# A change to a kernel

A Trainium2 kernel in raw Bass. Each change is traced through the code before it is run; then its result is given, and at the end why.

## The inputs

From the reference program:

~~~python
D_MODEL = 1024
BATCH = 1
SEQ = 256
DEPTH = 1
DEC_BATCH = 1
DEC_SEQ = 2048
PAST_LEN = 128
N_ATTN_HEADS = 4
QK_DIM = 64
V_DIM = 2 * QK_DIM
ATTN_WIDTH = N_ATTN_HEADS * V_DIM
QK_WIDTH = N_ATTN_HEADS * 2 * QK_DIM
N_FOURIER_GROUPS = 4
FOURIER_GROUP_DIM = 128
FOURIER_WIDTH = N_FOURIER_GROUPS * FOURIER_GROUP_DIM
MIX_WIDTH = ATTN_WIDTH + FOURIER_WIDTH
IN_WIDTH = 2 * QK_WIDTH + ATTN_WIDTH + FOURIER_WIDTH
D_FF = -(-8 * D_MODEL // (3 * 256)) * 256
ROPE_THETA = 10000.0
Q_BLOCK = 128
LN_EPS = 1e-5
ALPHA = (2 * DEPTH) ** 0.25
BETA = (8 * DEPTH) ** -0.25
N_MOD = 6
kernel_name = 'hymba_fnet_diffattn_deepnorm_encoder'
_drawn_inputs = setup_inputs
def setup_inputs(seed: int = 0) -> dict:
    key = jax.random.key(seed)
    ks = jax.random.split(key, 24)
    nrm = lambda k, shape, s: jax.random.normal(k, shape, jnp.float32) * s
    w_in = nrm(ks[4], (DEPTH, D_MODEL, IN_WIDTH), D_MODEL ** -0.5)
    v_scale = jnp.concatenate([jnp.ones((2 * QK_WIDTH,), jnp.float32),
                               jnp.full((ATTN_WIDTH,), BETA, jnp.float32),
                               jnp.ones((FOURIER_WIDTH,), jnp.float32)])
    w_in = w_in * v_scale
    return {
        'x_prompt': nrm(ks[0], (BATCH, SEQ, D_MODEL), 1.0),
        'x_sample': nrm(ks[1], (DEC_BATCH, DEC_SEQ, D_MODEL), 1.0),
        'c_prompt': nrm(ks[2], (BATCH, D_MODEL), 1.0),
        'c_sample': nrm(ks[3], (DEC_BATCH, D_MODEL), 1.0),
        'w_ada': nrm(ks[5], (DEPTH, D_MODEL, N_MOD * D_MODEL), 0.1 * D_MODEL ** -0.5),
        'b_ada': nrm(ks[6], (DEPTH, N_MOD * D_MODEL), 0.01),
        'w_in': w_in,
        'lambda_q1': nrm(ks[7], (DEPTH, QK_DIM), 0.1),
        'lambda_k1': nrm(ks[8], (DEPTH, QK_DIM), 0.1),
        'lambda_q2': nrm(ks[9], (DEPTH, QK_DIM), 0.1),
        'lambda_k2': nrm(ks[10], (DEPTH, QK_DIM), 0.1),
        'subln_g': 1.0 + nrm(ks[11], (DEPTH, V_DIM), 0.02),
        'w_fourier': nrm(ks[12], (DEPTH, N_FOURIER_GROUPS, FOURIER_GROUP_DIM, FOURIER_GROUP_DIM), FOURIER_GROUP_DIM ** -0.5),
        'w_out': nrm(ks[13], (DEPTH, MIX_WIDTH, D_MODEL), BETA * MIX_WIDTH ** -0.5),
        'ln1_g': 1.0 + nrm(ks[14], (DEPTH, D_MODEL), 0.02),
        'ln1_b': nrm(ks[15], (DEPTH, D_MODEL), 0.02),
        'w_gate': nrm(ks[16], (DEPTH, D_MODEL, D_FF), BETA * D_MODEL ** -0.5),
        'w_up': nrm(ks[17], (DEPTH, D_MODEL, D_FF), BETA * D_MODEL ** -0.5),
        'w_down': nrm(ks[18], (DEPTH, D_FF, D_MODEL), BETA * D_FF ** -0.5),
        'ln2_g': 1.0 + nrm(ks[19], (DEPTH, D_MODEL), 0.02),
        'ln2_b': nrm(ks[20], (DEPTH, D_MODEL), 0.02),
    }
def setup_inputs(seed=0):
    import zlib
    import numpy as np
    out = dict(_drawn_inputs(seed))
    spreads = {}
    factors = {'lambda_q1': 31.712,
     'lambda_k1': 49.64,
     'lambda_q2': 24.467,
     'lambda_k2': 38.392,
     'subln_g': 61.69,
     'ln1_g': 23.651,
     'ln1_b': 23.459,
     'ln2_g': 23.545,
     'ln2_b': 24.214,
     'w_gate': 4.852,
     'w_up': 4.733,
     'w_down': 4.731}
    for name, (base, spread) in spreads.items():
        noise = np.random.default_rng([zlib.crc32(name.encode()), seed]).standard_normal(out[name].shape)
        drawn = base * np.exp(spread * noise) if base else spread * noise
        out[name] = __import__('jax').numpy.asarray(drawn.astype(out[name].dtype))
    for name, factor in factors.items():
        out[name] = (out[name] * factor).astype(out[name].dtype)
    return out
~~~

## The kernel

This version passes the check below. Parts that the changes do not touch are left out, as marked.

~~~python
from contextlib import ExitStack
import math
import concourse.bass as bass
from concourse import mybir
F32 = mybir.dt.float32
F32R = mybir.dt.float32r
ALU = mybir.AluOpType
ACT = mybir.ActivationFunctionType
AX_X = mybir.AxisListType.X
P = 128
D = 1024
KD = D // P
PROMPT, SAMPLE = 256, 2048
PT, ST = PROMPT // P, SAMPLE // P
NT = PT + ST
HEADS, QK, MAPS = 4, 64, 2
# ... lines 17 to 20 left out
FT = FF // P
EPS = 1e-5
# ... lines 23 to 25 left out
BLOCK_TILES = 6
# ... lines 27 to 36 left out
    def sem(self, name):
        self.sems.append(self.nc.alloc_semaphore(f"{self.tag}_{name}"))
        return self.sems[-1]
# ... lines 40 to 68 left out
def project(nc, keep, x, cT, w_ada, b_ada, lam_in, mod_rows, w_in, w_hi, rope, qs_d, ks_d, v_d, up_d, fold_d, b0_d, mid_d, q_landed, k_first, stored):
    with ExitStack() as ctx:
# ... lines 71 to 77 left out
        stats, mv = s.sb("stats", [P, 2, 2, 6]), s.sb("mv", [P, 2, 4])
# ... lines 79 to 103 left out
        cols = qk_tp[:, 0, 0, 0:4 * KD].rearrange("p (n r) -> p n r", r=2)
# ... lines 105 to 113 left out
        var_done, rstd_done, xn_done, tp_done = s.sem("var_done"), s.sem("rstd_done"), s.sem("xn_done"), s.sem("tp_done")
# ... lines 115 to 130 left out
        ORDER = list(range(PT, NT)) + list(range(PT))
# ... lines 132 to 141 left out
        def _(sp):
# ... lines 143 to 156 left out
            def load_attention():
                sp.wait_ge(qk_stored, 64 * ST)
                sp.wait_ge(chunk_done[0], NT)
                for i in range(4):
                    for part in range(2):
                        at = 4 * (i // 2) + i % 2 * 2
# ... lines 163 to 167 left out
            def store_qk(t):
                sp.wait_ge(qklo_done, t + 1)
                cols = slice(ORDER[t] * P, (ORDER[t] + 1) * P)
# ... lines 171 to 187 left out
            def piece(n):
# ... lines 189 to 194 left out
                k, at = w_in_piece(n)
# ... lines 196 to 253 left out
        def _(act):
# ... lines 255 to 264 left out
            def split_w(n):
                k, at = w_in_piece(n)
# ... lines 267 to 300 left out
                nc.gpsimd.tensor_tensor(mv[:, t % 2, 3:4], mv[:, t % 2, 2:3], keep["minus_half"][:], ALU.pow).then_inc(rstd_done, 1)
# ... lines 302 to 352 left out
        def _(pe):
# ... lines 354 to 362 left out
            def products(c, k, slot):
                cols = slice(c * 512, (c + 1) * 512)
# ... lines 365 to 436 left out
        def _(dve):
            half = QK // 2
# ... lines 439 to 502 left out
            def take_sums(n):
                dve.wait_ge(sums_done, n + 1)
                at = slice(4 * (n % 2), 4 * (n % 2) + 4)
# ... lines 506 to 510 left out
            def split_w(n):
                k, at = w_in_piece(n)
# ... lines 513 to 515 left out
            def add_bias():
                for n in range(NCH):
# ... lines 518 to 521 left out
                    at = rows[:, n * 512:(n + 1) * 512]
# ... lines 523 to 613 left out
def ring_order():
    place = {}
    for N in range(LAST_STEP):
        C = N - 2
# ... lines 618 to 629 left out
def load_queries(sp, w_hi, qs_d, m, landed):
    head, pair = divmod(m, ST // 2)
    cols = slice(PROMPT + pair * 2 * P, PROMPT + (pair + 1) * 2 * P)
    for form in range(2):
        for part in range(2):
            rows = slice((part ^ form) * QK, (part ^ form) * QK + QK)
            i = 4 * (m % 2) + 2 * form
            sp.dma_start(w_hi[rows, i:i + MAPS, 512:768].bitcast(F32),
                         qs_d[head, part].rearrange("m c t -> c m t")[:, :, cols]).then_inc(landed[m % 2], 16)
def attention(nc, keep, w_hi, q_landed, k_first, left, qs_d, ks_d, v_d, att_d, ahead, up_d, tab_p, w_f, chan):
    with ExitStack() as ctx:
        s = Scope(nc, ctx, "att")
        SC = QK ** -0.5
        HALF = ST // 2 * P
# ... lines 644 to 655 left out
        total = s.sb("total", [P, 2, MAPS, 4])
# ... lines 657 to 683 left out
        bound_done, var_done, zs_done = s.sem("bound_done"), s.sem("var_done"), s.sem("zs_done")
# ... lines 685 to 702 left out
        def _(sp):
# ... lines 704 to 735 left out
            for N in range(LAST_STEP + 1):
# ... lines 737 to 753 left out
                for m in quads_with(lambda m: turned_in(m) + 3, N):
                    sp.wait_ge(*split_of(m))
                    for part, tile in ((0, f_hi), (1, f_lo)):
# ... lines 757 to 761 left out
                        else:
                            head, quarter = divmod(m, ST // 4)
                            cols = slice(PROMPT + quarter * 512, PROMPT + (quarter + 1) * 512)
                            sp.dma_start(att_d[part, head][:, cols], src).then_inc(stored[m % 2], 16)
# ... lines 766 to 769 left out
        def _(pe):
            def scores(N, mp, h):
# ... lines 772 to 774 left out
                if is_prompt(N):
                    if N == SAMPLE_STEPS and mp == 0:
                        pe.wait_ge(p_landed, 16 * 12)
                    for i in range(2):
                        head = 2 * (N - SAMPLE_STEPS) + i
                        for t in range(PT):
                            tokens = slice(t * P, (t + 1) * P)
                            dst = sc[:, x % 3, (2 * i + t) * PROMPT:(2 * i + t + 1) * PROMPT]
                            nc.tensor.matmul(dst, q_p(0, mp, head)[:, tokens], k_p[:, mp, head, :], start=True, stop=False)
                            m = nc.tensor.matmul(dst, q_p(1, mp, head)[:, tokens], k_p[:, mp, head, :], start=False, stop=True)
                else:
# ... lines 786 to 793 left out
                    for c in range(2):
                        dst = sc[:, x % 3, c * 512:(c + 1) * 512]
# ... lines 796 to 834 left out
            for N in range(LAST_STEP):
                C = N - 2
# ... lines 837 to 851 left out
        def _(act):
            def take(key):
                act.wait_ge(ring_full, place[key] + 1)
            def store_weights(C, item):
# ... lines 856 to 859 left out
                if is_prompt(C):
                    dst = w_p[:, m % 2, 2 * item:2 * item + 2, :].rearrange("p k (t q) -> p t k q", t=PT)
                    src = ring[:].rearrange("p (t k) q -> p t k q", t=PT)
                else:
                    dst = w[:, m % 2, 4 * item:4 * item + 4, C % 4 * P:(C % 4 + 1) * P]
                    src = ring[:]
                nc.scalar.activation(dst, src, ACT.Copy).then_inc(ring_read, 1)
            def exponential(N, mp, h):
# ... lines 868 to 873 left out
                if is_prompt(N):
                    act.wait_ge(bound_done, quad_of(N) - 1)
                    for i in range(4):
                        cols = slice(i * PROMPT, (i + 1) * PROMPT)
# ... lines 878 to 883 left out
            for N in range(LAST_STEP):
                C = N - 2
# ... lines 886 to 907 left out
        def _(pool):
            pool.wait_ge(ready, 1)
            def bounds(m):
                pool.wait_ge(ratio_done, last_of(m) + 1)
                if m >= 4:
                    pool.wait_ge(var_done, m - 3)
# ... lines 914 to 920 left out
            def squares(m):
                pool.wait_ge(ring_read, place["y", m] + 1)
                if m:
                    pool.wait_ge(var_done, m)
                nc.gpsimd.tensor_tensor(y2[:], y[:, m % 2], y[:, m % 2], ALU.mult).then_inc(y2_done, 1)
            def rescale(m):
                slot = m % 2
                pool.wait_ge(var_done, m + 1)
# ... lines 929 to 956 left out
        def _(dve):
# ... lines 958 to 975 left out
            def ratios(B):
                slot, m = B % 2, quad_of(B)
                dve.wait_ge(exp_done, half_place(B, 1, halves_of(B) - 1) + 1)
                if is_prompt(B):
                    nc.vector.reciprocal(ratio[:, slot, 4:8], total[:, m % 2, 1, :])
                    dve.drain()
                    nc.vector.scalar_tensor_tensor(ratio[:, slot, 0:4], ratio[:, slot, 4:8], keep["neg_lam"][:, 0:1],
                                                   total[:, m % 2, 0, :], ALU.mult, ALU.mult).then_inc(ratio_done, 1)
# ... lines 984 to 994 left out
            def weigh(B, half):
# ... lines 996 to 1002 left out
                m.then_inc((w_done, w2_done)[half], 1)
            def variance(m):
# ... lines 1005 to 1019 left out
                nc.vector.tensor_scalar(var[:, slot], var[:, slot], 1e-30, None, ALU.max).then_inc(var_done, 1)
# ... lines 1021 to 1051 left out
FFN_ORDER = list(range(PT, NT)) + list(range(PT))
# ... lines 1053 to 1062 left out
def fourier_to_end(nc, keep, ahead, x, fold_d, b0_d, mid_d, up_d, tab_p, tab_s, signs, att_d, w_out, mod_rows, ln1_g, ln1_b, x1_d, h7_d,
                   total_d, w_gu, w_dn, ln2_g, ln2_b, y):
    with ExitStack() as ctx:
# ... lines 1066 to 1103 left out
        bank = s.ps("bank", [P, 8, 512])
# ... lines 1105 to 1131 left out
        BLOCKS, TILES, PARTS = NT // BLOCK_TILES, BLOCK_TILES, FT // 2
        PAIRS = TILES // 2
        HALF = PAIRS * P
        BANKS = 2 * TILES
        CHUNKS7 = OPERANDS * PAIRS
        RINGS = (6, 8, 8)
        DOWN_ORDER = (0, 2, 1, 3, 4, 5)
# ... lines 1139 to 1147 left out
        norm_g, norm_b = plain[:, 0:D], plain[:, D:2 * D]
# ... lines 1149 to 1152 left out
        total = cut_plain(10240, D, "j", j=TILES)
        gate2 = x1_n
        dn_raw = ahead[:].rearrange("p (i h) c -> p i (h c)", i=2)
        stats = s.sb("stats", [P, 2, 6])
        mv = s.sb("mv", [P, TILES, 6])
        gu = bank[:, 2:6, :]
# ... lines 1159 to 1162 left out
        dnhi_done, dnlo_done = s.sem("dnhi_done"), s.sem("dnlo_done")
# ... lines 1164 to 1166 left out
        bank_read = [s.sem(f"bank{i}_read") for i in range(4)]
        mult_done, ahi_done, alo_done = s.sem("mult_done"), s.sem("ahi_done"), s.sem("alo_done")
        dn_done, added = s.sem("dn_done"), s.sem("added")
        row2_landed = s.sem("row2_landed")
        x1_landed = [s.sem("x1_landed0"), s.sem("x1_landed1")]
        gated, summed = s.sem("gated"), s.sem("summed")
        var_done, rstd_done, normed = s.sem("var_done"), s.sem("rstd_done"), s.sem("normed")
        scaled, y_done = s.sem("scaled"), s.sem("y_done")
# ... lines 1175 to 1186 stand in the diff
            return io[:, i, :] if place_of(F) == "io" else raw[:, i, :, :].rearrange("p h c -> p (h c)")
        def raw_block(F, i, h):
            return raw_rows(F, i)[:, h * 512:(h + 1) * 512]
        def raw_ready(F):
            sem = {"io": io_landed, "raw": raw_landed}[place_of(F)]
            return sem, 32 * sum(place_of(f) == place_of(F) for f in range(F + 1))
# ... lines 1193 to 1201 left out
        def norms_late(b, part):
            return b > 0 and 2 <= part < 2 + TILES
        def late_place(b, part):
            return TILES * (b - 1) + part - 2
        LAST = NT - TILES
        END = PARTS * BLOCKS - 1
        def a_of(G):
            return (last_a_hi, last_a_lo) if G == END else (a_hi, a_lo)
        def dn_of(G):
            return (last_dn_hi, last_dn_lo) if G == END else (dn_hi, dn_lo)
        def last_gate(n, half):
            return gate2[:, half * 512:(half + 1) * 512] if n < TILES - PT else (both, less)[half]
        def gated_dn(n):
            return raw[:, n % 4, :, :].rearrange("p h c -> p (h c)") if n % 4 < 2 else dn_raw[:, n % 4 - 2, :]
# ... lines 1216 to 1241 left out
        def _(sp):
# ... lines 1243 to 1267 left out
            def store_operand(t, j, src, done):
                pos = (t - PT) % NT
                dst = h7_d[pos // BLOCK_TILES, j, pos % BLOCK_TILES // 2].rearrange("p (k q) -> p k q", q=P)
                sp.dma_start(dst, src).then_inc(done, 16)
# ... lines 1272 to 1301 left out
            def down_weights(part, G):
# ... lines 1303 to 1307 left out
                else:
                    sp.wait_ge(dnlo_done, 2 * G)
                for i in range(2):
                    sp.dma_start(dn_raw[:, i, :], w_dn.rearrange("t p (i c) -> t i p c", i=2)[part][i]).then_inc(dnraw_landed[i], 16)
            def hidden(b, j, q):
# ... lines 1313 to 1315 left out
                elif c == 0 and b == 0:
                    sp.wait_ge(mlo_done, PT + 12)
                    sp.wait_ge(wlo_done, OPERANDS)
                elif c == 4 and b == 0:
                    sp.wait_ge(mlo_done, NT)
                elif c == 0 and b > 1:
                    sp.wait_ge(late_stored, 16 * TILES * (b - 1))
                elif c == 4 and b:
                    sp.wait_ge(dnlo_done, 2 * PARTS * b)
                sp.dma_start(h_in(b, c), h7_d[b, j, q]).then_inc(h_ready(b, c)[0], 16)
            def store_total(b, pos):
                j = DOWN_ORDER[pos]
                sp.wait_ge(added, BANKS * (PARTS * (b + 1) - 1) + 2 * pos + 2)
                sp.dma_start(total_d[b, j], total[:, j, :]).then_inc(total_stored[j], 16)
            def load_late(b, part):
                if late_place(b, part):
                    sp.wait_ge(late_stored, 16 * late_place(b, part))
                sp.dma_start(io[:, 0, :], x1_d[FFN_ORDER[late_place(b, part)]]).then_inc(late_landed, 16)
                sp.dma_start(io[:, 1, :], total_d[b - 1, part - 2]).then_inc(late_landed, 16)
            def store_late(b, part):
                sp.wait_ge(y_done, late_place(b, part) + 1)
                sp.dma_start(y[FFN_ORDER[late_place(b, part)]], io[:, 1, :]).then_inc(late_stored, 16)
            def residual(n):
                if n >= 2:
                    sp.wait_ge(summed, NT - TILES + n - 1)
# ... lines 1341 to 1352 stand in the diff
            sp.dma_start(across_raw, signs[0:1, :]).then_inc(small_landed, 16)
            for i in range(2, CHUNKS):
                load_chunk(i)
                if i % 2 and i // 2 - 1 < KD:
                    load_wo(i // 2 - 1)
                if i == 8:
# ... lines 1359 to 1371 left out
            for r in range(NT - 1):
# ... lines 1373 to 1381 left out
                if r == 15:
                    operands_stored(PT + TILES)
# ... lines 1384 to 1406 left out
            def rows_of_the_norm():
                sp.dma_start(gate2, mod_rows[1:2, G2 * D:(G2 + 1) * D].to_broadcast([P, D])).then_inc(row2_landed, 16)
                operands_stored(NT)
                sp.dma_start(norm_g, ln2_g.to_broadcast([P, D])).then_inc(row2_landed, 16)
                sp.dma_start(norm_b, ln2_b.to_broadcast([P, D])).then_inc(row2_landed, 16)
                for i in range(2):
                    sp.wait_ge(x1_stored[i], 16 * NT // 2)
            def step(b, part, G):
# ... lines 1415 to 1432 left out
                if closes(part) and not is_last(b, part):
# ... lines 1434 to 1437 left out
                    for pos in range(TILES):
# ... lines 1439 to 1443 left out
            residual(2)
            residual(3)
            sp.wait_ge(wlo_done, OPERANDS * 2 * PARTS * BLOCKS)
            for half in range(2):
                at = G2 * D + half * 512
# ... lines 1449 to 1456 stand in the diff
            def split_chunk(i):
                if i:
                    act.wait_ge(tab_landed[i % 3], 16 * (i // 3 + (i % 3 > 0)))
                if i >= 2:
                    act.wait_ge(chunk_used, i - 1)
# ... lines 1462 to 1470 left out
            def split_sums(part):
# ... lines 1472 to 1474 left out
                for g in range(GROUPS):
                    nc.scalar.activation(sum_hi[:, g, :], bank[:, first_bank(part) + g, :], ACT.Copy).then_inc(shi_done, 1)
            def take_direct(part):
                for g in range(GROUPS):
# ... lines 1479 to 1481 left out
                    nc.scalar.activation(direct[:, g, :], bank[:, first_bank(part) + g, :], ACT.Copy).then_inc(direct_done, 1)
# ... lines 1483 to 1500 left out
            def moments1(t):
                rows, at = x1[:, t % 2, :], mv1[:, 1, t % 2, :]
# ... lines 1503 to 1512 left out
                nc.scalar.activation(x1_n, rows, ACT.Square, bias=at[:, 4:5], accum_out=at[:, 1:2]).then_inc(var2_done, 1)
# ... lines 1514 to 1541 left out
            def split_down(G, i):
# ... lines 1543 to 1545 left out
                elif G:
                    act.wait_ge(dn_done, BANKS * G)
                nc.scalar.activation(dn_of(G)[0][:, i, :], dn_raw[:, i, :], ACT.Copy).then_inc(dnhi_done, 1)
            def copy_first(F, dst):
                act.wait_ge(prod_done, OPERANDS * F + 1)
                nc.scalar.activation(dst, gu[:, 0, 0:HALF], ACT.Copy).then_inc(x_done, 1)
            def first_of_gate(G):
                if G:
                    act.wait_ge(alo_done, 4 * G - 3)
# ... lines 1555 to 1557 left out
            def silu(G, i, c):
                bank, reads = {(0, 0): (3, 2 * G + 1), (1, 0): (0, 2 * G + 1), (1, 1): (1, 4 * G + 2), (0, 1): (2, 4 * G + 2)}[i, c]
                act.wait_ge(bank_read[bank], reads)
                nc.scalar.activation(sil[:, i, c, :], sil[:, i, c, :], ACT.Silu).then_inc(silu_done, 1)
            def split_a(G, n):
# ... lines 1563 to 1566 left out
                elif n == 0 and G:
                    act.wait_ge(dn_done, BANKS * G)
                nc.scalar.activation(a_of(G)[0][:, i, c, :], sil[:, i, c, :], ACT.Copy).then_inc(ahi_done, 1)
            def normalise(N, tile, at):
                act.wait_ge(rstd_done, N + 1)
                nc.scalar.activation(tile, tile, ACT.Identity, bias=at[:, 5:6], scale=at[:, 3:4]).then_inc(normed, 1)
            for i in range(CHUNKS):
                split_chunk(i)
                if i == 0:
                    act.wait_ge(chan_done, 1)
                    for tr in range(2):
                        nc.scalar.activation(chan_hi[:, tr, :], bank[:, 4 + tr, :], ACT.Copy).then_inc(chi_done, 1)
                if i == 1:
# ... lines 1580 to 1583 left out
                    nc.scalar.activation(mid_hi[:], bank[:, 6, 0:2 * GROUPS].rearrange("p (g c) -> p g c", c=2), ACT.Copy).then_inc(midhi_done, 1)
# ... lines 1585 to 1587 left out
                if i == last_chunk(PROMPT_SET) + 4:
                    for g in range(GROUPS):
                        act.wait_ge(mixed, g + 1)
                        nc.scalar.activation(f_p[:, g, :], bank[:, g, 0:PROMPT], ACT.Copy).then_inc(fp_done, 1)
# ... lines 1592 to 1681 left out
            def moments(n):
                tile, at = total[:, DOWN_ORDER[n], :], mv[:, n, :]
                act.drain()
                act.wait_ge(complete, n + 1)
                nc.scalar.activation(other, tile, ACT.Copy, accum_out=at[:, 0:1])
                act.drain()
                nc.scalar.activation(at[:, 4:5], at[:, 0:1], ACT.Copy, scale=-1.0 / D)
# ... lines 1689 to 1699 stand in the diff
                pool.wait_ge(tabhi_done, i + 1)
                nc.gpsimd.tensor_tensor(tab_lo[:, i % 2, :], tab_raw[i % 3], tab_hi[:, i % 2, :].bitcast(F32),
                                        ALU.subtract).then_inc(tablo_done, 1)
            def split_wo(k):
                pool.wait_ge(wo_hi_done, k + 1)
# ... lines 1705 to 1710 left out
            def rstd1(t):
                pool.wait_ge(var1_done, t + 1)
                nc.gpsimd.tensor_tensor(mv1[:, 0, t % 2, 3:4], mv1[:, 0, t % 2, 2:3], keep["minus_half"][:],
                                        ALU.pow).then_inc(rstd1_done, 1)
            def rstd2(t):
                pool.wait_ge(var2_done, t + 1)
                nc.gpsimd.tensor_scalar(mv1[:, 1, t % 2, 2:3], mv1[:, 1, t % 2, 1:2], 1.0 / D, EPS, ALU.mult, ALU.add)
                pool.drain()
                nc.gpsimd.tensor_tensor(mv1[:, 1, t % 2, 3:4], mv1[:, 1, t % 2, 2:3], keep["minus_half"][:], ALU.pow)
# ... lines 1720 to 1736 left out
            def split_h(b, j):
                for q in range(PAIRS):
# ... lines 1739 to 1743 left out
                    cols = slice(q * P, (q + 1) * P)
                    nc.gpsimd.tensor_tensor(h_lo[j][:, :, cols], src, h_hi[j][:, :, cols].bitcast(F32), ALU.subtract).then_inc(hlo_pool, 1)
            def split_a(G, n):
# ... lines 1747 to 1749 left out
                nc.gpsimd.tensor_tensor(lo[:, i, c, :], sil[:, i, c, :], hi[:, i, c, :].bitcast(F32), ALU.subtract).then_inc(alo_done, 1)
            def rstd(N, at):
                pool.wait_ge(var_done, N + 1)
                nc.gpsimd.tensor_tensor(at[:, 3:4], at[:, 2:3], keep["minus_half"][:], ALU.pow)
                pool.drain()
                nc.gpsimd.tensor_tensor(at[:, 5:6], at[:, 4:5], at[:, 3:4], ALU.mult).then_inc(rstd_done, 1)
            def gate_sums(n):
                pool.wait_ge(added, BANKS * (END - 2) + 2 * n + 2)
# ... lines 1758 to 1763 left out
            def scale(N, tile):
                pool.wait_ge(normed, N + 1)
                nc.gpsimd.tensor_tensor(tile, tile, norm_g[:], ALU.mult).then_inc(scaled, 1)
# ... lines 1767 to 1795 left out
            def step(b, part, G):
                F = 2 * G
                refills = closes(part) and not is_last(b, part)
                if norms_late(b, part - 1):
                    shift(io[:, 1, :]).then_inc(y_done, 1)
# ... lines 1801 to 1818 left out
                elif is_last(b, part):
                    for n in range(4):
                        split_a(G, n)
                    for n in range(TILES - PT, TILES):
# ... lines 1823 to 1833 left out
            parts(step)
            def last_rstd(n):
                at = mv[:, n, :]
                pool.wait_ge(var_done, LAST + n + 1)
                nc.gpsimd.tensor_scalar(at[:, 2:3], at[:, 1:2], 1.0 / D, EPS, ALU.mult, ALU.add)
                pool.drain()
# ... lines 1840 to 1847 stand in the diff
                part, k = chunk_place(i)
                base = first_bank(part)
                if k == 0:
                    if part == 0:
                        pe.wait_ge(clo_done, 2)
                    if part == 1:
# ... lines 1854 to 1860 left out
                for g in range(GROUPS):
                    if part == 0 and k == 0 and g >= 2:
                        pe.wait_ge((midlo_done, mid_out)[g - 2], 1)
                    rows = slice(g * P, (g + 1) * P)
                    dst = bank[:, base + g, :]
                    stop = k == (PT - 1 if part == PROMPT_SET else 3)
                    nc.tensor.matmul(dst, op_hi[:, i % 3, rows], tab_hi[:, i % 2, :], start=(k == 0), stop=False)
                    nc.tensor.matmul(dst, op_hi[:, i % 3, rows], tab_lo[:, i % 2, :], start=False, stop=False)
                    if part == 0 and k == 0:
# ... lines 1870 to 1872 left out
                        nc.tensor.matmul(dst, b0_hi[:, rows], across, start=False, stop=False)
                        nc.tensor.matmul(dst, b0_lo[:, rows], across, start=False, stop=False)
                    m = nc.tensor.matmul(dst, op_lo[:, i % 3, rows], tab_hi[:, i % 2, :], start=False, stop=stop)
                m.then_inc(chunk_used, 1)
            def channels(dst, tr, g, hi, lo, start, stop):
# ... lines 1878 to 1881 left out
            def mix_channels(part):
                for g in range(GROUPS):
                    pe.wait_ge(slo_done, GROUPS * (part + 1) + g + 1)
                    if part == PROMPT_SET:
                        for tr in range(2):
                            cols = slice(tr * PROMPT, (tr + 1) * PROMPT)
# ... lines 1888 to 1903 left out
            def products(t, half):
# ... lines 1905 to 1913 left out
                for k in range(4 * half, 4 * half + 4):
                    if t == 0:
                        pe.wait_ge(wo_lo_done, k + 1)
                    for c in range(2):
                        cols = slice(c * 512, (c + 1) * 512)
                        dst = acc[:, slot, c, :]
# ... lines 1920 to 1958 left out
            def phase(b, part, F):
                for j in range(OPERANDS):
# ... lines 1961 to 1972 left out
                    bank = j % 4
                    if j == 4:
                        pe.wait_ge(x_done, F + 1)
                    elif j > 4:
                        pe.wait_ge(bank_read[bank], 2 * F + 1)
                    elif F:
                        pe.wait_ge(bank_read[bank], F if bank in (0, 3) else 2 * F)
                    dst = gu[:, bank, 0:HALF]
                    for k in range(4):
                        cols = slice(k * P, (k + 1) * P)
                        nc.tensor.matmul(dst, w_hi[:, j, cols], h_hi[j][:, k, :], start=(k == 0), stop=False)
                        nc.tensor.matmul(dst, w_hi[:, j, cols], h_lo[j][:, k, :], start=False, stop=False)
                        m = nc.tensor.matmul(dst, w_lo[:, j, cols], h_hi[j][:, k, :], start=False, stop=(k == 3))
                    m.then_inc(prod_done, 1)
            def down(G):
                pe.wait_ge(dnlo_done, 2 * G + 2)
                for m_ in range(BANKS):
                    if m_ == 0:
                        pe.wait_ge(alo_done, 4 * G + 2)
                        if G == 0:
                            pe.wait_ge(gated1, NT)
                    if m_ == 2 and G == 0:
                        pe.wait_ge(h2_done, NT)
                    if m_ == 4:
                        pe.wait_ge(alo_done, 4 * G + 4)
                    if m_ >= 4 or G:
                        pe.wait_ge(added, BANKS * G + m_ - 3)
                    down_products(G, m_, True, True).then_inc(dn_done, 1)
            def down_products(G, m_, first, final):
                pos, half = divmod(m_, 2)
# ... lines 2003 to 2009 stand in the diff
                    nc.tensor.matmul(dst, hi[:, i, c, tokens], w_hi[:, i, cols], start=(first and i == 0), stop=False)
# ... lines 2011 to 2037 stand in the diff
                    last_two_downs()
                elif closes(part):
                    down(G)
            parts(step)
        @block.vector
        def _(dve):
# ... lines 2044 to 2047 left out
            def split_sums(part):
                for g in range(GROUPS):
                    dve.wait_ge(shi_done, GROUPS * (part + 1) + g + 1)
                    nc.vector.tensor_tensor(sum_lo[:, g, :], bank[:, first_bank(part) + g, :], sum_hi[:, g, :].bitcast(F32),
                                            ALU.subtract).then_inc(slo_done, 1)
            def combine(par):
                base = first_bank(2 * par + 1)
                dve.wait_ge(direct_done, GROUPS * (par + 1))
                for g in range(GROUPS):
                    dve.wait_ge(mixed, GROUPS * (2 * par + 2) + g + 1)
                    cos, sin = direct[:, g, :], bank[:, base + g, :]
# ... lines 2059 to 2080 left out
            def variance1(slot, src):
# ... lines 2082 to 2086 left out
                nc.vector.tensor_scalar(mv1[:, 0, slot, 2:3], mv1[:, 0, slot, 1:2], EPS, None, ALU.add).then_inc(var1_done, 1)
# ... lines 2088 to 2138 left out
            def split_h(b, j):
                for q in on_vector(b, j):
# ... lines 2141 to 2143 left out
                    cols = slice(q * P, (q + 1) * P)
                    nc.vector.tensor_tensor(h_lo[j][:, :, cols], src, h_hi[j][:, :, cols].bitcast(F32), ALU.subtract).then_inc(hlo_dve, 1)
            def split_down(G, i):
                dve.wait_ge(dnhi_done, 2 * G + i + 1)
                hi, lo = dn_of(G)
                nc.vector.tensor_tensor(lo[:, i, :], dn_raw[:, i, :], hi[:, i, :].bitcast(F32), ALU.subtract).then_inc(dnlo_done, 1)
# ... lines 2150 to 2152 left out
            def take_u(F, c):
                dve.wait_ge(x_done, F + 1)
                take(F, 1, c[:, 0, 0, :], c[:, 0, 1, :]).then_inc(bank_read[1], 1)
                dve.drain()
            def take_v(F, c):
                take(F, 2, c[:, 0, 1, :], c[:, 1, 1, :]).then_inc(bank_read[2], 1)
                dve.drain()
            def take_c11(F, c):
                take(F, 3, c[:, 0, 0, :], c[:, 0, 0, :]).then_inc(bank_read[3], 1)
            def take_c21(F, c):
                take(F, 4, c[:, 1, 1, :], c[:, 1, 0, :]).then_inc(bank_read[0], 1)
                dve.drain()
            def take_c22(F, c):
                take(F, 5, c[:, 1, 1, :], c[:, 1, 1, :])
                take(F, 5, c[:, 0, 1, :], c[:, 0, 1, :]).then_inc(bank_read[1], 1)
                dve.drain()
            def take_c12(F, c):
                take(F, 6, c[:, 0, 1, :], c[:, 0, 1, :]).then_inc(bank_read[2], 1)
# ... lines 2171 to 2180 left out
            def variance(tile, at):
                dve.drain()
                for i in range(2):
                    nc.vector.bn_stats(stats[:, i, :], tile[:, i * 512:(i + 1) * 512])
                dve.drain()
                nc.vector.bn_aggr(at[:, 0:2], stats[:])
                dve.drain()
                nc.vector.tensor_scalar(at[:, 4:5], at[:, 0:1], -1.0, None, ALU.mult)
                nc.vector.tensor_scalar(at[:, 2:3], at[:, 1:2], EPS, None, ALU.add).then_inc(var_done, 1)
            def residual(n):
                dve.wait_ge(gated, LAST + n + 1)
                dve.wait_ge(x1_landed[n % 2], 16 * (n // 2 + 1))
                add_residual(total[:, DOWN_ORDER[n], :], io[:, n % 2, :])
            def gate_last(n):
                if n == 0:
                    dve.wait_ge(wlo_done, OPERANDS * 2 * PARTS * BLOCKS)
                if n == TILES - PT:
# ... lines 2198 to 2204 stand in the diff
                tile = total[:, DOWN_ORDER[n], :]
                nc.vector.tensor_tensor(tile, tile, gated_dn(n), ALU.add).then_inc(complete, 1)
            def finish(n):
                dve.wait_ge(normed, LAST + n + 1)
                halves = [total[:, DOWN_ORDER[n], :512], total[:, DOWN_ORDER[n], 512:]]
                nc.vector.tensor_tensor(halves[0], halves[0], norm_g[:, :512], ALU.mult)
                nc.vector.tensor_tensor(halves[1], halves[1], norm_g[:, 512:], ALU.mult)
                dve.drain()
                nc.vector.tensor_tensor(halves[0], halves[0], norm_b[:, :512], ALU.add).then_inc(y_done, 1)
                nc.vector.tensor_tensor(halves[1], halves[1], norm_b[:, 512:], ALU.add).then_inc(y_done, 1)
            def down(b, part, G, beside):
                dve.drain()
                for m in range(BANKS):
                    j, half = DOWN_ORDER[m // 2], m % 2
                    dve.wait_ge(dn_done, BANKS * G + m + 1)
                    dst = total[:, j, half * 512:(half + 1) * 512]
                    if part == 0:
                        if b and half == 0:
# ... lines 2223 to 2226 left out
                        nc.vector.tensor_copy(dst, dn(m)).then_inc(added, 1)
                    else:
                        nc.vector.tensor_tensor(dst, dst, dn(m), ALU.add).then_inc(added, 1)
# ... lines 2230 to 2241 left out
            for i in range(CHUNKS):
# ... lines 2243 to 2257 left out
                if i == 2:
                    dve.wait_ge(mid_mixed, 1)
                    nc.vector.tensor_copy(f_all[:, 0, :, 1, 0], bank[:, 7, 0:2 * GROUPS:2]).then_inc(mid_out, 1)
# ... lines 2261 to 2282 left out
            def step(b, part, G):
# ... lines 2284 to 2299 left out
                if G:
                    dve.wait_ge(alo_done, 4 * G)
# ... lines 2302 to 2344 left out
                elif G:
# ... lines 2346 to 2363 left out
                multiply(G, 2)
                take_c12(F + 1, up)
                multiply(G, 3)
                if G == 0:
                    operands(NT - 4)
                if refills:
# ... lines 2370 to 2385 stand in the diff
    mod_rows = scratch("scr_mod_rows", [2, MOD])
    qs_d, ks_d = (scratch("scr_" + n, [HEADS, 2, MAPS, QK, NT * P]) for n in ("qs_d", "ks_d"))
    v_d = scratch("scr_v_d", [NT, P, 512])
    up_d = scratch("scr_up_d", [PT, P, 512])
    fold_d = scratch("scr_fold_d", [4, 4, P, 512])
    b0_d = scratch("scr_b0_d", [1, 512])
# ... lines 2392 to 2396 left out
    with ExitStack() as ctx:
        s = Scope(nc, ctx, "keep")
        keep = {
            "ident": s.sb("ident", [P, P]), "ones": s.sb("ones", [P, P]), "minus_half": s.sb("minus_half", [P, 1]),
# ... lines 2401 to 2480 left out
~~~

## The check

Each version is built for the chip and then run in the instruction-level simulator with its race detector on. The run must end, and the outputs must be finite and agree with the reference within bounds. A version can fail by a data race, a semaphore race, a deadlock, NaN or inf, wrong values, a read of memory that it has not written, or a refusal by the build. The simulator fills memory that was never written with NaN and refuses most reads of bytes that still belong to an earlier tile. The race detector takes semaphore waits and drains, with what follows from them, as order. Queue order serves between TensorE's matmuls and transposes, except in the row-tile case below; on another engine it does not order a compute instruction's write after an earlier compute instruction's read, whatever the distance. It also counts as data races, when nothing orders them, two engines on one PSUM bank and 32-partition quadrant, reads included; two matmuls from different row tiles of one tiling mode into one bank and quadrant; and two Pool instructions in which different Q7 cores both read or both write the same 16 partitions, the cores being counted from each operand's start partition. A wait on an engine's compute instruction covers its earlier compute instructions. Most reads of SBUF or PSUM bytes last written under another tensor's name are refused, padding included.

## Change 1, to the kernel above

~~~diff
--- before.py
+++ after.py
@@ -1175,12 +1175,15 @@
         late_landed, late_stored, y_stored = s.sem("late_landed"), s.sem("late_stored"), s.sem("y_stored")
         total_stored = [s.sem(f"total_stored{i}") for i in range(TILES)]
         complete = s.sem("complete")
+        pool_scaled, last_var_done = s.sem("pool_scaled"), s.sem("last_var_done")
         block = ctx.enter_context(nc.Block())
         def parts(step, first=0):
             for G in range(first, BLOCKS * PARTS):
                 step(G // PARTS, G % PARTS, G)
         def dn(m):
             return bank[:, (6, 7, 0, 1)[m % 4], :]
+        def last_dn(m):
+            return bank[:, (6, 7, 0, 1, 5, 2, 3, 4)[m % 8], :]
         def place_of(F):
             return "io" if F % (2 * PARTS) == 2 else "raw"
         def raw_rows(F, i):
@@ -1341,12 +1344,14 @@
                 if n == 0:
                     sp.wait_ge(late_stored, 16 * (NT - TILES))
                 sp.dma_start(io[:, n % 2, :], x1_d[FFN_ORDER[NT - TILES + DOWN_ORDER[n]]]).then_inc(x1_landed[n % 2], 16)
+            def store_half(n, half):
+                j = DOWN_ORDER[n]
+                cols = slice(half * 512, (half + 1) * 512)
+                sp.dma_start(y[FFN_ORDER[LAST + j]][:, cols], total[:, j, cols]).then_inc(y_stored, 16)
             def finish(n):
-                j = DOWN_ORDER[n]
                 for half in range(2):
-                    cols = slice(half * 512, (half + 1) * 512)
                     sp.wait_ge(y_done, LAST + 2 * n + half + 1)
-                    sp.dma_start(y[FFN_ORDER[LAST + j]][:, cols], total[:, j, cols]).then_inc(y_stored, 16)
+                    store_half(n, half)
             load_chunk(1)
             sp.dma_start(b0_raw, b0_d).then_inc(small_landed, 16)
             sp.dma_start(mid_raw, mid_d).then_inc(small_landed, 16)
@@ -1449,8 +1454,15 @@
                 sp.dma_start((both, less)[half], mod_rows[0:1, at:at + 512].to_broadcast([P, 512])).then_inc(row2_landed, 16)
             residual(4)
             residual(5)
-            for n in range(TILES):
+            for n in range(TILES - 2):
                 finish(n)
+            for half in range(2):
+                sp.wait_ge(y_done, LAST + 2 * (TILES - 2) + half + 1)
+                store_half(TILES - 1, half)
+            sp.wait_ge(pool_scaled, 1)
+            store_half(TILES - 2, 1)
+            sp.wait_ge(y_done, LAST + 2 * (TILES - 2) + 3)
+            store_half(TILES - 2, 0)
             sp.wait_ge(y_stored, 32 * TILES)
         @block.scalar
         def _(act):
@@ -1689,11 +1701,9 @@
                 act.drain()
                 nc.scalar.activation(other, tile, ACT.Square, bias=at[:, 4:5], accum_out=at[:, 1:2]).then_inc(var_done, 1)
             other = up[:].rearrange("p i c t -> p (i c t)")[:, 0:D]
-            for n in range(TILES + 1):
-                if n < TILES:
-                    moments(n)
-                if n:
-                    normalise(LAST + n - 1, total[:, DOWN_ORDER[n - 1], :], mv[:, n - 1, :])
+            for n in range(TILES - 1):
+                moments(n)
+                normalise(LAST + n, total[:, DOWN_ORDER[n], :], mv[:, n, :])
         @block.gpsimd
         def _(pool):
             def split_table(i):
@@ -1840,8 +1850,20 @@
                 nc.gpsimd.tensor_tensor(at[:, 3:4], at[:, 2:3], keep["minus_half"][:], ALU.pow)
                 pool.drain()
                 nc.gpsimd.tensor_tensor(at[:, 5:6], at[:, 4:5], at[:, 3:4], ALU.mult).then_inc(rstd_done, 1)
-            for n in range(TILES):
+            def rstd_of_the_last():
+                at = mv[:, TILES - 1, :]
+                pool.wait_ge(last_var_done, 1)
+                nc.gpsimd.tensor_tensor(at[:, 3:4], at[:, 2:3], keep["minus_half"][:], ALU.pow).then_inc(rstd_done, 1)
+            def finish_half(n):
+                half = total[:, DOWN_ORDER[n], 512:]
+                pool.wait_ge(normed, LAST + n + 1)
+                nc.gpsimd.tensor_tensor(half, half, norm_g[:, 512:], ALU.mult)
+                pool.drain()
+                nc.gpsimd.tensor_tensor(half, half, norm_b[:, 512:], ALU.add).then_inc(pool_scaled, 1)
+            for n in range(TILES - 1):
                 last_rstd(n)
+            rstd_of_the_last()
+            finish_half(TILES - 2)
         @block.tensor
         def _(pe):
             def sums(i):
@@ -2003,7 +2025,7 @@
                 q, c = divmod(DOWN_ORDER[pos], 2)
                 hi, lo = a_of(G)
                 w_hi, w_lo = dn_of(G)
-                dst = dn(m_)
+                dst = last_dn(m_) if G >= END - 1 else dn(m_)
                 tokens = slice(q * P, (q + 1) * P)
                 cols = slice(half * 512, (half + 1) * 512)
                 for i in range(2):
@@ -2011,27 +2033,32 @@
                     nc.tensor.matmul(dst, hi[:, i, c, tokens], w_lo[:, i, cols], start=False, stop=False)
                     m = nc.tensor.matmul(dst, lo[:, i, c, tokens], w_hi[:, i, cols], start=False, stop=(final and i == 1))
                 return m
+            def first_banks_of_the_end():
+                pe.wait_ge(dnlo_done, 2 * END)
+                pe.wait_ge(alo_done, 4 * END)
+                for m_ in range(4):
+                    pe.wait_ge(added, BANKS * (END - 2) + BANKS - 3 + m_)
+                    down_products(END - 1, m_, True, False)
             def last_two_downs():
+                for m_ in range(4, 8):
+                    pe.wait_ge(bank_read[(3, 0, 1, 2)[m_ - 4]], (2 * END + 2, 2 * END + 2, 4 * END + 4, 4 * END + 4)[m_ - 4])
+                    down_products(END - 1, m_, True, False)
+                pe.wait_ge(dnlo_done, 2 * END + 2)
+                pe.wait_ge(alo_done, 4 * END + 2)
                 for m_ in range(BANKS):
-                    if m_ == 0:
-                        pe.wait_ge(dnlo_done, 2 * END)
-                        pe.wait_ge(alo_done, 4 * END)
-                        for ahead_ in range(4):
-                            pe.wait_ge(added, BANKS * (END - 2) + BANKS - 3 + ahead_)
-                            down_products(END - 1, ahead_, True, False)
-                        pe.wait_ge(dnlo_done, 2 * END + 2)
-                        pe.wait_ge(alo_done, 4 * END + 2)
                     if m_ == 4:
                         pe.wait_ge(alo_done, 4 * END + 4)
-                    if m_ >= 4:
-                        pe.wait_ge(added, BANKS * (END - 1) + m_ - 3)
+                    if m_ >= 8:
+                        pe.wait_ge(added, BANKS * (END - 1) + m_ - 7)
                         down_products(END - 1, m_, True, False)
                     down_products(END, m_, False, True).then_inc(dn_done, 1)
             def step(b, part, G):
                 phase(b, part, 2 * G)
                 if G == 0:
                     turn(NT - 2)
-                if part and G < END:
+                if G == END:
+                    first_banks_of_the_end()
+                elif part:
                     down(G - 1)
                 phase(b, part, 2 * G + 1)
                 if G == END:
@@ -2198,7 +2225,7 @@
                     dve.wait_ge(row2_landed, 80)
                 for half in range(2):
                     dve.wait_ge(dn_done, BANKS * (END - 1) + 2 * n + half + 1)
-                    nc.vector.tensor_tensor(gated_dn(n)[:, half * 512:(half + 1) * 512], dn(2 * n + half),
+                    nc.vector.tensor_tensor(gated_dn(n)[:, half * 512:(half + 1) * 512], last_dn(2 * n + half),
                                             last_gate(n, half), ALU.mult).then_inc(added, 1)
             def add_last(n):
                 dve.drain()
@@ -2370,16 +2397,52 @@
                     split_h(b + 1, 0)
                     down(b, part, G, beside_up)
             parts(step)
+            def half_of_the_last(half):
+                n = TILES - 1
+                cols = slice(half * 512, (half + 1) * 512)
+                tile, product = total[:, DOWN_ORDER[n], cols], gated_dn(n)[:, cols]
+                dve.wait_ge(dn_done, BANKS * (END - 1) + 2 * n + half + 1)
+                nc.vector.tensor_tensor(product, last_dn(2 * n + half), last_gate(n, half), ALU.mult).then_inc(added, 1)
+                dve.drain()
+                nc.vector.tensor_tensor(tile, tile, product, ALU.add)
+                dve.drain()
+                nc.vector.bn_stats(stats[:, half, :], tile)
+            def finish_the_last():
+                tile, at = total[:, DOWN_ORDER[TILES - 1], :], mv[:, TILES - 1, :]
+                dve.drain()
+                nc.vector.bn_aggr(at[:, 0:2], stats[:])
+                dve.drain()
+                nc.vector.tensor_scalar(at[:, 2:3], at[:, 1:2], EPS, None, ALU.add).then_inc(last_var_done, 1)
+                nc.vector.tensor_scalar(at[:, 4:5], at[:, 0:1], -1.0, None, ALU.mult)
+                dve.drain()
+                for half in range(2):
+                    cols = slice(half * 512, (half + 1) * 512)
+                    nc.vector.scalar_tensor_tensor(tile[:, cols], tile[:, cols], at[:, 4:5], norm_g[:, cols], ALU.add, ALU.mult)
+                dve.wait_ge(rstd_done, LAST + TILES)
+                dve.drain()
+                for half in range(2):
+                    cols = slice(half * 512, (half + 1) * 512)
+                    nc.vector.scalar_tensor_tensor(tile[:, cols], tile[:, cols], at[:, 3:4], norm_b[:, cols],
+                                                   ALU.mult, ALU.add).then_inc(y_done, 1)
+            def finish_first_half(n):
+                half = total[:, DOWN_ORDER[n], :512]
+                dve.wait_ge(normed, LAST + n + 1)
+                nc.vector.tensor_tensor(half, half, norm_g[:, :512], ALU.mult)
+                dve.drain()
+                nc.vector.tensor_tensor(half, half, norm_b[:, :512], ALU.add).then_inc(y_done, 1)
             residual(2)
-            for n in range(TILES):
+            for n in range(TILES - 1):
                 gate_last(n)
                 add_last(n)
                 if n < TILES - 3:
                     residual(n + 3)
                 if n > 1:
                     finish(n - 2)
-            finish(TILES - 2)
-            finish(TILES - 1)
+            half_of_the_last(0)
+            finish(TILES - 3)
+            half_of_the_last(1)
+            finish_the_last()
+            finish_first_half(TILES - 2)
 def layer(nc, a):
     def scratch(name, shape, dt=F32):
         return nc.dram_tensor(name, shape, dt, kind="Internal").ap()
~~~

### Trace

1. The hunks in diff order:
 - New semaphores `pool_scaled` and `last_var_done`, and `last_dn(m)` over PSUM banks 6,7,0,1,5,2,3,4.
 - SP: `store_half` is split out. The tail stores tiles n=0..3, then n=5 (both halves), then n=4 half 1, then n=4 half 0.
 - ACT: `moments(n)` and `normalise(n)` now alternate, for n=0..4 only.
 - Pool: `last_rstd` runs for n=0..4, then `rstd_of_the_last` and `finish_half(4)`.
 - PE: the END-1 products for m_=0..3 move between the last two phases. m_=4..7 go into banks 5,2,3,4.
 - DVE: `gate_last` reads `last_dn`. Tile n=5 is gated, added and normalised on DVE. Tile n=4 is finished half on DVE and half on Pool.

2. Constants. D_FF = 2816, so FT=22 and PARTS=11. NT=18, TILES=6, BLOCKS=3, END=32, BANKS=12, LAST=12.

3. `first_banks_of_the_end` stands after phase F=64. Could its banks still hold unread sums? It waits for `added` at 12*30+9+m_, which is 369..372. In down(30), bank 6 was last used by m=8, whose add is number 369; bank 1 was last used by m=11, number 372. The counts match bank by bank.

4. Can the earlier placement deadlock? Its waits are `dnlo_done` 64 and `alo_done` 128. An ordinary `down(G-1)` at that same point waits for `dnlo_done` 2G and for `alo_done` up to 4G, the same formulas. PE reaches phase 63 only after down(30)'s m_=11 saw `added` 368. DVE's down(30) loop therefore stands before its F=63 takes and runs on to 372 without PE's later work. DVE itself waits `alo_done, 4 * G` in its step. Its exact order around `split_down(31)` is left out; the printed lines give no dependence on F=65.

5. Banks for m_=4..7. `gu = bank[:, 2:6, :]`, so `bank_read[3],[0],[1],[2]` guard PSUM banks 5,2,3,4, the same order as `last_dn(4..7)`. Are the values final? Per F, bank_read[0] and [3] rise by one (c21, c11); [1] and [2] rise by two (u and c22, v and c12). After F=65 they are 66, 66, 132, 132. The code asks 2*32+2=66 and 4*32+4=132. ACT's `copy_first` read of gu bank 0 precedes PE's own j=4 use through `x_done`. Every reader is covered, so no bank conflict arises there.

6. Reuse for m_=8..11: PE waits for `added` 372+m_-7, that is 373..376. `last_dn(8..11)` returns to banks 6,7,0,1, read by the gating of m=0..3, which makes exactly those increments. DVE reaches them in `gate_last(0)` and `gate_last(1)` on `dn_done` 373..376, which PE gives from m_=0..3 before needing 8. No cycle.

7. Accumulation. END-1 opens each bank with `first` True and no final; END adds with `first` False. Between opening and closing banks 6,7,0,1, phase 65 uses only banks 2..5. The Trainium skill says a first matmul clears the written bits of its own 2 KiB bank only, so the open partial sums survive. `dn_done` still gets one increment per m_, 373..384, and DVE's last waits are 372+10+1 and +2.

8. ACT chain. `normalise(n)` waits `rstd_done` 12+n+1, which Pool gives after `var_done` 12+n+1 from `moments(n)`. That also orders the in-place write after ACT's own Square read. `complete` reaches 5, and ACT asks for at most 5. The next `moments` begins with a drain, which covers reuse of `other`.

9. Tile 5 on DVE. `residual(5)` runs at n=2. `gated_dn(5)` is raw[:,1], last read by `add_last(1)`; the drain at the start of `add_last(2)` orders the new write after that read. The `both`/`less` rows: `row2_landed` 80 is awaited at n=4. Product, drain, add, drain, `bn_stats` on each half, drain, `bn_aggr`: each read follows a drain. The Trainium skill warns that without such a separator a same-engine [P,1] statistic is read stale; the drain before the first `scalar_tensor_tensor` covers at[:, 4:5].

10. Does DVE write mv[:, 5] over an earlier reader? If the late norms used that slot, their Pool and ACT reads end by `normed` 12. DVE has waited `normed` 16 in `finish(3)` before `bn_aggr`. Pool reads at[:, 2:3] on `last_var_done`, attached to its writer, and writes only column 3 while DVE writes column 4: distinct bytes. `rstd_done` reaches 17 from n=0..4 and 18 from the last, all on Pool, and DVE asks for 18.

11. Arithmetic. `bn_aggr` gives mean and variance; column 2 is var+EPS, and its power -0.5 is the scale. DVE forms (x-mean)*g, then *rstd + b. The order of factors is harmless. The first step has a drain before it, the second its wait plus a drain.

12. Tile 4. ACT's `normed` 17 releases DVE on columns 0..511 and Pool on 512..1023, disjoint. Pool reaches `finish_half` after `last_var_done`, which DVE gives before `finish_first_half`; DVE needs no Pool result there except rstd 18, issued earlier. Pool drains between multiply and add. norm_g and norm_b reach Pool ordered through DVE's wait of 80, `complete` 5, ACT, then `normed`.

13. Stores. `y_done` is 12 from the late tiles, 20 after finish(0..3), 21 and 22 for tile 5's halves, and 23 for tile 4's first half. SP waits up to 20, then 21, 22, `pool_scaled` 1, then 23, each naming the right half. Twelve stores of 16 give 192 = 32*6.

14. Operands: each new DVE operation has at most one PSUM input, Pool touches only SBUF, and all start at partition 0. The `scalar_tensor_tensor` argument order matches the one in `ratios`.

15. Forecast. The riskiest new access is PE's writing of the gate/up banks 5,2,3,4 for the down sums; the `bank_read` values 66 and 132 close it. The remaining doubt is the unprinted DVE and Pool order in the last step. A pass is expected.

Verdict before the run: it passes the check (chance of passing: 87 in 100).

### Result

The version passed the check. It also gave the right result on a Trainium2 chip.

## Why change 1 passed

A near version failed with a semaphore race:

~~~text
SemaphoreRace: DVE (I-31438) increments semaphore 195:tail_var_done from 17 to 18 and is not ordered after Pool (I-16567)'s wait for it >= 17, which can be met by Activation (I-14843) (incremented it to 17) and also by this update: on hardware the wait may pass after either.
~~~

From that version to this one:

~~~diff
--- before.py
+++ after.py
@@ -1176,5 +1176,5 @@
         total_stored = [s.sem(f"total_stored{i}") for i in range(TILES)]
         complete = s.sem("complete")
-        pool_scaled = s.sem("pool_scaled")
+        pool_scaled, last_var_done = s.sem("pool_scaled"), s.sem("last_var_done")
         block = ctx.enter_context(nc.Block())
         def parts(step, first=0):
@@ -1853,5 +1853,5 @@
             def rstd_of_the_last():
                 at = mv[:, TILES - 1, :]
-                pool.wait_ge(var_done, LAST + TILES)
+                pool.wait_ge(last_var_done, 1)
                 nc.gpsimd.tensor_tensor(at[:, 3:4], at[:, 2:3], keep["minus_half"][:], ALU.pow).then_inc(rstd_done, 1)
             def finish_half(n):
@@ -2413,5 +2413,5 @@
                 nc.vector.bn_aggr(at[:, 0:2], stats[:])
                 dve.drain()
-                nc.vector.tensor_scalar(at[:, 2:3], at[:, 1:2], EPS, None, ALU.add).then_inc(var_done, 1)
+                nc.vector.tensor_scalar(at[:, 2:3], at[:, 1:2], EPS, None, ALU.add).then_inc(last_var_done, 1)
                 nc.vector.tensor_scalar(at[:, 4:5], at[:, 0:1], -1.0, None, ALU.mult)
                 dve.drain()
~~~

The case is decided by the message's rule: an increment that a wait does not count, but by which the wait could also be met, must be ordered after that wait or after the increments that the wait counts. The place most likely to break was the handoff of the last tile's variance from DVE to Pool.

`moments(n)` on ACT raises `var_done` to 17 at n=4, and Pool's `last_rstd(4)` waits for `LAST + n + 1` = 17. In the near version, `finish_the_last` on DVE also raised `var_done`. Before that point the furthest DVE has waited on ACT's tail is `normed` 16, in `finish(3)`. ACT issues that normalise before `moments(4)`, so DVE's update can arrive first and lift 16 to 17. Pool's wait would then pass before tile 4's squares are summed. The message names exactly this: DVE's increment from 17 to 18 is not ordered after Pool's wait for >= 17, which ACT's increment can also meet.

Here DVE increments `last_var_done`, and `rstd_of_the_last` waits `pool.wait_ge(last_var_done, 1)`, so 17 on `var_done` can come from ACT alone. In the kernel before the change, `moments` ran for all six tiles on ACT, so the tail's increments all came from one engine.

The trace in hindsight. The forecast was right. Step 10 comes nearest to the cause: it pairs `last_var_done` with its writer and notes that DVE has waited for `normed` 16 before `bn_aggr`. It never asks what would follow if DVE raised `var_done`, so the separate semaphore is used without being tested as the line that prevents a race. Step 8 counts `var_done` 12+n+1 correctly, 17 at n=4. The bank counts 369..372, 66 and 132, and the store counts 20 to 23, recount as stated. Step 4 rested on left-out DVE lines, as it says, and step 5's reader list on the unprinted body of `take`. The simulator pass settles its doubt about a hang and a race there; the right result on the chip is a separate run.

To carry over. When one iteration of a loop moves to another engine, check whether its increment still goes to a semaphore that the old engine raises, and whether any wait on a lower value could be met by the new increment first.
